# A change to a kernel

A Trainium2 kernel in raw Bass for eight cores. Each change is traced through the code before it is run; then its result is given, and at the end why.

## The inputs

From the reference program:

~~~python
D_MODEL = 1024
BATCH = 8
SEQ = 4096
DEPTH = 2
DEC_BATCH = 8
DEC_SEQ = 2048
PAST_LEN = 128
N_MEM = 256
D_FF = 4 * D_MODEL
CROSS_HEADS = 4
CROSS_HEAD_DIM = D_MODEL // CROSS_HEADS
S5_WIDTH = D_MODEL // 2
S5_GROUP = 16
S5_GROUPS = S5_WIDTH // S5_GROUP
S5_STATE = 64
SGU_WIDTH = D_MODEL // 2
SGU_HEADS = 4
SGU_HEAD_DIM = SGU_WIDTH // SGU_HEADS
SGU_CHUNK = 128
AB_IN = S5_WIDTH + 2 * SGU_WIDTH
AB_OUT = S5_WIDTH + SGU_WIDTH
POOL_WINDOWS = (2, 4, 8, 16)
POOL_GROUPS = len(POOL_WINDOWS)
POOL_GROUP_DIM = D_MODEL // POOL_GROUPS
N_EVEN = (DEPTH + 1) // 2
N_ODD = DEPTH // 2
EPS = 1e-6
kernel_name = "hybrid_s5_sgu_pool_macaron_encoder"
def setup_inputs(seed: int = 0) -> dict:
    key = jax.random.key(seed)
    keys = iter(jax.random.split(key, 48))
    f32 = jnp.float32
    def nrm(shape, scale):
        return jax.random.normal(next(keys), shape, f32) * scale
    def gain(shape):
        return 1.0 + 0.01 * jax.random.normal(next(keys), shape, f32)
    D, F, G, P, C = D_MODEL, D_FF, S5_GROUPS, S5_STATE, S5_GROUP
    inp = {}
    inp['x_prompt'] = nrm((BATCH, SEQ, D), 1.0)
    inp['x_sample'] = nrm((DEC_BATCH, DEC_SEQ, D), 1.0)
    inp['mem_prompt'] = nrm((BATCH, N_MEM, D), 1.0)
    inp['mem_sample'] = nrm((DEC_BATCH, N_MEM, D), 1.0)
    inp['ffn1_norm'] = gain((DEPTH, D))
    inp['ffn1_w_gate'] = nrm((DEPTH, D, F), D ** -0.5)
    inp['ffn1_w_up'] = nrm((DEPTH, D, F), D ** -0.5)
    inp['ffn1_w_down'] = nrm((DEPTH, F, D), F ** -0.5)
    inp['mix_norm'] = gain((DEPTH, D))
    inp['ab_w_in'] = nrm((N_EVEN, D, AB_IN), D ** -0.5)
    inp['s5_lambda_re'] = -0.5 + 0.01 * jax.random.normal(next(keys), (N_EVEN, 2, G, P), f32)
    inp['s5_lambda_im'] = (np.pi * jnp.arange(P, dtype=f32)
                           + 0.01 * jax.random.normal(next(keys), (N_EVEN, 2, G, P), f32))
    inp['s5_log_dt'] = jax.random.uniform(next(keys), (N_EVEN, 2, G), f32,
                                          minval=math.log(1e-3), maxval=math.log(1e-1))
    inp['s5_b_re'] = nrm((N_EVEN, 2, G, P, C), (2 * C) ** -0.5)
    inp['s5_b_im'] = nrm((N_EVEN, 2, G, P, C), (2 * C) ** -0.5)
    inp['s5_c_re'] = nrm((N_EVEN, 2, G, C, P), P ** -0.5)
    inp['s5_c_im'] = nrm((N_EVEN, 2, G, C, P), P ** -0.5)
    inp['s5_d'] = nrm((N_EVEN, S5_WIDTH), 1.0)
    inp['s5_w_glu'] = nrm((N_EVEN, S5_WIDTH, S5_WIDTH), S5_WIDTH ** -0.5)
    inp['sgu_norm_g'] = gain((N_EVEN, SGU_WIDTH))
    inp['sgu_norm_b'] = nrm((N_EVEN, SGU_WIDTH), 0.01)
    inp['sgu_w_s'] = nrm((N_EVEN, SGU_HEADS, SGU_CHUNK, SGU_CHUNK), SGU_CHUNK ** -0.5)
    inp['sgu_b_s'] = gain((N_EVEN, SGU_HEADS, SGU_CHUNK))
    inp['ab_w_out'] = nrm((N_EVEN, AB_OUT, D), AB_OUT ** -0.5)
    inp['pool_w'] = nrm((N_ODD, POOL_GROUPS, POOL_GROUP_DIM, POOL_GROUP_DIM), POOL_GROUP_DIM ** -0.5)
    inp['pool_scale'] = gain((N_ODD, D))
    inp['cross_norm'] = gain((DEPTH, D))
    inp['mem_norm'] = gain((DEPTH, D))
    inp['cross_w_q'] = nrm((DEPTH, D, D), D ** -0.5)
    inp['cross_w_kv'] = nrm((DEPTH, D, 2 * D), D ** -0.5)
    inp['cross_w_o'] = nrm((DEPTH, D, D), D ** -0.5)
    inp['ffn2_norm'] = gain((DEPTH, D))
    inp['ffn2_w_gate'] = nrm((DEPTH, D, F), D ** -0.5)
    inp['ffn2_w_up'] = nrm((DEPTH, D, F), D ** -0.5)
    inp['ffn2_w_down'] = nrm((DEPTH, F, D), F ** -0.5)
    inp['final_norm'] = gain((D,))
    return inp
~~~

## The kernel

This version passes the check below. Parts that the changes do not touch are left out, as marked.

~~~python
import math
import numpy as np
import concourse.bass as bass
import concourse.mybir as mybir
from concourse.bass_utils import run_bass_kernel_spmd
F32 = mybir.dt.float32
BF16 = mybir.dt.bfloat16
I32 = mybir.dt.int32
ALU = mybir.AluOpType
AF = mybir.ActivationFunctionType
AX = mybir.AxisListType
D = 1024
DT = 8
# ... lines 14 to 17 left out
NMEM = 256
NT = 1024
# ... lines 20 to 22 left out
RING = 16
HOLD = 8
XB = DT * XW * 4
HB = DT * NT * 2
# ... lines 27 to 29 left out
OFF_ACT = OFF_H1 + HB
NACT = 16
OFF_TMP = OFF_ACT + NACT * NT * 2
# ... lines 33 to 36 left out
TB = 16
S5C = dict(LR=0, LI=32, LDT=64, BR=96, BI=608, CR=1120, CI=1632, DL=2144, N=2176)
class Buf:
    __slots__ = ("w", "r")
    def __init__(self):
        self.w = None
        self.r = {}
# ... lines 44 to 56 left out
class KB:
    NS = 64
    def __init__(self, nc, sems):
# ... lines 60 to 63 left out
        for nm in ("pe", "act", "dve", "pool", "sp"):
# ... lines 65 to 67 left out
        self.gen = [self.new_dsem() for _ in range(16)]
# ... lines 69 to 114 left out
    def op(self, en, reads, writes, meth, **kw):
        if not self.live:
            return
        eng = self.E[en]
        self._waits(eng, reads, writes)
        eng.n += 1
        eng.prog.append(("i", meth, kw, eng.si, eng.n))
        self._commit(eng, (eng.si, eng.n), reads, writes)
    def group(self, en, reads, writes, calls):
        if not self.live:
            return
        eng = self.E[en]
        self._waits(eng, reads, writes)
        for (m, kw) in calls[:-1]:
            eng.prog.append(("i", m, kw, None, 0))
        eng.n += 1
        eng.prog.append(("i", calls[-1][0], calls[-1][1], eng.si, eng.n))
        self._commit(eng, (eng.si, eng.n), reads, writes)
    def dma(self, reads, writes, out, in_, dsem=None, q="sp", **kw):
        if not self.live:
            return
        eng = self.E[q]
        if dsem is None:
            dsem = self.gen[self.geni % len(self.gen)]
            self.geni += 1
        extra = [(dsem.si, dsem.count)] if dsem.count else []
        self._waits(eng, reads, writes, extra)
        dsem.count += 16
        eng.prog.append(("i", "dma_start", dict(out=out, in_=in_, **kw), dsem.si, dsem.count))
        self._commit(eng, (dsem.si, dsem.count), reads, writes)
# ... lines 145 to 156 left out
    def emit(self):
# ... lines 158 to 173 left out
        sl = self.semlist
        def replay(h, prog, attach=True):
            pend = []
            for it in prog:
# ... lines 178 to 189 left out
                ins = getattr(h, it[1])(**it[2])
                if pend:
                    ins._wait_ge(pend[-1][0], pend[-1][1])
                pend = []
                if it[3] is not None:
                    if it[3] in comp_si:
                        if (it[3], it[4]) in remap:
                            ins.then_inc(sl[it[3]], 1)
                    else:
                        ins.then_inc(sl[it[3]], 16)
# ... lines 200 to 248 left out
    for nm in VEC_NAMES:
# ... lines 250 to 277 left out
class Norm:
    def __init__(self, vname, xk, c, hk, on_done=None, gate=None, lag=16):
        self.vname, self.xk, self.c, self.hk = vname, xk, c, hk
        self.n = 0
        self.on_done, self.gate, self.lag = on_done, gate, lag
        self.on_part = None
class Prog:
    def __init__(self, NU, table):
        self.NU, self.table = NU, table
    def reset(self):
# ... lines 288 to 294 left out
        self.hver = {}
        self.sgi = self.sqi = self.rsi = self.pbi = 0
        self.bg_on = False
        self.dyb_b, self.xs_b = {}, {}
        self.smat_b = [Buf() for _ in range(16)]
# ... lines 300 to 305 stand in the diff
        self.xr_b = [Buf(), Buf()]
        self.xt_b = [Buf(), Buf()]
        self.wbf_b = [Buf() for _ in range(self.NU)]
        self.lnst_b = [Buf(), Buf()]
        self.kv_b = [Buf(), Buf()]
        self.ring_b = [Buf() for _ in range(RING)]
        self.psum_b = [Buf() for _ in range(8)]
        self.x_b = [[[Buf() for _ in range(2)] for _ in range(DT)] for _ in range(2)]
        self.xh_b = [Buf(), Buf()]
        self.h_b = [[[Buf() for _ in range(2)] for _ in range(DT)] for _ in range(2)]
        self.act_b = [[Buf() for _ in range(2)] for _ in range(NACT)]
        self.sq_b = [Buf() for _ in range(4)]
        self.rs_b = [Buf() for _ in range(3)]
        self.acc_b = [Buf(), Buf()]
        self.aopen = [None, None]
        self.sg_b = [Buf() for _ in range(4)]
        self.tb = [Buf() for _ in range(18)]
        self.yb_b = [[Buf() for _ in range(2)] for _ in range(4)]
        self.vln_b = [Buf() for _ in range(4)]
        self.c_b = Buf()
    def direct(self, upto):
        kb = self.kb
        while self.wissued < upto:
            k = self.wissued
            v, b = self.dst[k % len(self.dst)]
# ... lines 331 to 338 left out
    def direct_load(self):
        while self.dld < min(self.ndir, self.wissued + len(self.dst)):
            v, b = self.dst[self.dld % len(self.dst)]
            self.kb.dma([], [b], out=v, in_=self.wall[:, self.dld * 1024:(self.dld + 1) * 1024])
            self.dld += 1
    def direct_store(self, k):
        self.kb.dma([self.ring_b[k % RING]], [self.wbf_b[k]], out=self.wbf[:, k * 1024:(k + 1) * 1024],
                    in_=self.ring[:, k % RING, :])
    def wnext(self, name, idx):
# ... lines 348 to 350 left out
        if self.dry:
# ... lines 352 to 354 left out
        kb = self.kb
# ... lines 356 to 358 left out
        while self.wissued < limit:
# ... lines 360 to 366 left out
            s0 = j0 % RING
            p0 = pos[sched[j0]]
            self.bg_need(p0 + n)
            kb.dma([self.wbf_b[p0 + k] for k in range(n)], [self.ring_b[s0 + k] for k in range(n)],
                   out=self.ring[:, s0:s0 + n, :],
                   in_=self.wbf[:, p0 * 1024:(p0 + n) * 1024].rearrange("p (u n) -> p u n", u=n),
                   dsem=self.ring_d[s0])
            self.wissued = j1
        assert self.wissued > i
        return i
    def av(self, dt, off_bytes, dims):
# ... lines 378 to 383 stand in the diff
        assert self.dry or i < self.wissued <= i + RING, (i, self.wissued)
        return self.ring[:, i % RING, lo:lo + n]
    def rb(self, i):
        return self.ring_b[i % RING]
    def ps(self):
        i = self.psi % self.nbank
        self.psi += 1
        return self.psum[:, i, :], self.psum_b[i]
    def build(self):
        import contextlib
        nc = bass.Bass("TRN2", target_bir_lowering=False)
# ... lines 395 to 403 left out
        self.Dz = [nc.dram_tensor(f"Dz{q}", [4, 128, TB, n // TB], BF16) for q, n in enumerate((LP, LS))]
        self.Dg = [nc.dram_tensor(f"Dg{q}", [4, TB, 128, n // TB], BF16) for q, n in enumerate((LP, LS))]
# ... lines 406 to 411 left out
        with contextlib.ExitStack() as st:
            def sb(name, shape, dt):
                return st.enter_context(nc.sbuf_tensor(name, shape, dt))
            self.ar_bf = sb("arena", [128, ARENA // 2], BF16)
            self.ar_f32 = self.ar_bf.bitcast(F32)
            self.X = [self.av(F32, o, [[XW, DT], [1, XW]]) for o in (OFF_X0, OFF_X1)]
            self.H = [self.av(BF16, o, [[NT, DT], [1, NT]]) for o in (OFF_H0, OFF_H1)]
            self.act = self.av(BF16, OFF_ACT, [[NT, NACT], [1, NT]])
            self.ring = self.av(BF16, OFF_RING, [[1024, RING], [1, 1024]])
            self.sq = sb("sq", [128, 4, 512], BF16)
            self.rs = sb("rs", [128, 3, 512], F32)
            self.acc = sb("acc", [128, 2, 512], F32)
            self.sg = sb("sg", [128, 4, 512], BF16)
            self.vecs = sb("vecs_sb", [128, len(VEC_NAMES) * 8], F32)
            self.ones = sb("ones", [128, 128], BF16)
            self.epsc = sb("epsc", [128, 1], F32)
# ... lines 428 to 437 stand in the diff
            self.wst = self.av(BF16, OFF_TMP + 16384, [[1, 512]])
            self.bsr = self.av(BF16, OFF_TMP + 17408, [[1, 512]])
            self.ybt = self.av(BF16, OFF_TMP, [[NT, 4], [1, NT]])
            self.vlnt = self.av(BF16, OFF_TMP + 8192, [[512, 4], [1, 512]])
            self.psum = st.enter_context(nc.psum_tensor("psum", [128, 8, 512], F32))
            sems = [st.enter_context(nc.semaphore(f"s{i}")) for i in range(64)]
            self.kb = KB(nc, sems)
            self.ring_d = [self.kb.new_dsem() for _ in range(RING)]
            self.sched = []
            self.dry = True
            self.reset()
            self.body()
            self.order = list(dict.fromkeys(self.sched))
# ... lines 451 to 453 left out
            self.dry = False
# ... lines 455 to 463 left out
    def xc(self, xk, d, c):
        return self.X[xk][:, d, HALO + 512 * c:HALO + 512 * c + 512]
    def hc(self, hk, d, c):
        return self.H[hk][:, d, 512 * c:512 * c + 512]
    def inherit(self, bufs, olds):
        for o in olds:
            toks = list(o.r.items()) + ([o.w] if o.w is not None else [])
            for b in bufs:
                for (si, v) in toks:
                    if b.r.get(si, 0) < v:
                        b.r[si] = v
    def arow(self, r, c0=0, cn=NT):
# ... lines 476 to 480 left out
    def delay(self, n, fn):
        self.dq.append((self.mmc + n, fn))
# ... lines 483 to 510 left out
    def norm_add(self, nm, d):
        si = self.sqi % 4
        self.sqi += 1
        xb, xv = self.x_b[nm.xk][d][nm.c], self.xc(nm.xk, d, nm.c)
        a, ab = self.acc[:, nm.c, :], self.acc_b[nm.c]
        if nm.n == 0:
            assert self.aopen[nm.c] is None, (nm.vname, nm.c)
            self.aopen[nm.c] = nm
            self.kb.op("act", [xb], [ab], "activation", out=a, in_=xv, func=AF.Square)
        else:
            assert self.aopen[nm.c] is nm
            si = self.sqi % 4
            self.sqi += 1
            sv, sb = self.sq[:, si, :], self.sq_b[si]
            self.kb.op("act", [xb], [sb], "activation", out=sv, in_=xv, func=AF.Square)
            last = nm.n == DT - 1
            self.kb.op("pool", [ab, sb], [sb if last else ab], "tensor_tensor", out=sv if last else a, in0=a, in1=sv,
                       op=ALU.add)
        nm.n += 1
        if nm.n == DT:
            self.aopen[nm.c] = None
            self.delay(nm.lag, lambda: self.norm_mm(nm, si))
    def norm_mm(self, nm, si):
        pt, b = self.ps()
        self.kb.group("pe", [self.sq_b[si], self.c_b], [b],
                      [("matmul", dict(out=pt, lhsT=self.ones[:], rhs=self.sq[:, si, :], start=True, stop=True))])
        ri = self.rs_finish(pt, b, 512)
        self.delay(6, lambda: self.norm_apply(nm, ri))
    def rs_finish(self, pt, b, n):
        kb = self.kb
        ri = self.rsi
        self.rsi += 1
        kb.op("act", [b, self.c_b], [self.rs_b[ri % 3]], "activation", out=self.rs[:, ri % 3, 0:n], in_=pt[:, 0:n],
              func=AF.Ln, bias=self.epsc[:], scale=1.0 / D)
        kb.op("act", [self.rs_b[ri % 3]], [self.rs_b[ri % 3]], "activation", out=self.rs[:, ri % 3, 0:n],
              in_=self.rs[:, ri % 3, 0:n], func=AF.Exp, scale=-0.5)
        return ri
    def norm_apply(self, nm, ri, d0=0):
        if nm.gate is not None and not nm.gate():
            self.delay(8, lambda: self.norm_apply(nm, ri))
            return
        kb = self.kb
        assert self.rsi - ri <= 3, (nm.vname, ri, self.rsi)
        for d in range(d0, d0 + 2):
            xb = self.x_b[nm.xk][d][nm.c]
            if nm.hk is None:
                dst, dst_b = self.xc(nm.xk, d, nm.c), xb
            else:
                dst, dst_b = self.hc(nm.hk, d, nm.c), self.h_b[nm.hk][d][nm.c]
            kb.op("dve", [xb, self.c_b, self.rs_b[ri % 3]], [dst_b], "scalar_tensor_tensor",
                  out=dst, in0=self.xc(nm.xk, d, nm.c), scalar=self.vcol(nm.vname, d), in1=self.rs[:, ri % 3, :],
                  op0=ALU.mult, op1=ALU.mult)
        if nm.on_part is not None:
            nm.on_part(nm.c, d0)
        if d0 + 2 < DT:
            self.delay(8, lambda: self.norm_apply(nm, ri, d0 + 2))
            return
        if nm.hk is not None:
            self.hver[(nm.hk, nm.c)] = nm.vname
        if nm.on_done is not None:
            nm.on_done()
    def norms(self, vname, xk, hk, on_done=None, gate=None, lag=16):
        return [Norm(vname, xk, c, hk, None if on_done is None else (lambda c=c: on_done(c)), gate, lag)
                for c in range(2)]
    def x_add(self, pt, pb, xk, d, c, nm=None, scalar=None):
# ... lines 576 to 585 left out
        kb = self.kb
# ... lines 587 to 603 left out
    def ffn(self, which, layer, xk, hk, nm=None, on_x=None, bg=None, drain=True):
# ... lines 605 to 611 left out
        for hf in range(2):
            fs = list(range(16 * hf, 16 * hf + 16))
            if hf == 0:
                sl = [(self.wnext(f"{which}_gate{layer}", f), self.wnext(f"{which}_up{layer}", f)) for f in fs[:4]]
# ... lines 616 to 628 left out
            for d in range(DT):
                if hf == 1 and d >= 4:
                    continue
                sl = [self.wnext(f"{which}_down{layer}", d * 4 + 2 * hf + q) for q in range(2)]
# ... lines 633 to 643 left out
    def kv_gen(self, layer, seq, x1=False):
        kb = self.kb
# ... lines 646 to 654 left out
        kb.dma([], mfb, out=mfv, in_=srcv[:, :, seq * NMEM:(seq + 1) * NMEM])
        for _ in range(4):
            yield
        pt, pb = self.ps()
# ... lines 659 to 671 left out
        ri = self.rs_finish(pt, pb, NMEM)
# ... lines 673 to 687 left out
        for nb in range(2):
            sl = [self.wnext(f"wv{layer}", nb * 4 + q) for q in range(4)]
# ... lines 690 to 698 left out
        kb = self.kb
# ... lines 700 to 702 left out
        for mt in range(2):
# ... lines 704 to 710 left out
    def att_pv(self, hd, c, P, Pb):
        kb = self.kb
        pt, pb = self.ps()
        self.pe(pb, [([Pb[mt]], dict(out=pt, lhsT=self.ones[:], rhs=P[:, mt, :], start=(mt == 0), stop=(mt == 1)))
                     for mt in range(2)], [self.c_b])
        ri = self.rsi % 3
# ... lines 717 to 727 left out
    def cross(self, layer, xk, hk, nm, bg=None):
        kb = self.kb
# ... lines 730 to 742 left out
        sl = [self.wnext(f"wq{layer}", dt) for dt in range(DT)]
# ... lines 744 to 753 left out
        sl = [self.wnext(f"wo{layer}", dt) for dt in range(DT)]
# ... lines 755 to 764 left out
    def body(self):
        kb = self.kb
        kb.dma([], [self.c_b], out=self.vecs[:], in_=self.vecs_d.ap())
        kb.op("pool", [], [self.c_b], "memset", ap=self.ones[:], constant=1.0)
        kb.op("pool", [], [self.c_b], "memset", ap=self.epsc[:], constant=EPS)
        self.bg_init()
        seqs = [(1, LP, LS), (0, 0, LP)]
        tiles = [(sq_, t0, s0, sl) for (sq_, s0, sl) in seqs for t0 in range(s0, s0 + sl, NT)]
        for c in range(2):
            for d in range(0, DT, 4):
                self.load_c(self.xT, [], 0, tiles[0][1], c, d0=d, dn=4)
            if c == 0 and not self.dry:
                self.dst = [(self.av(F32, OFF_TMP + 4096 * k, [[1, 1024]]), Buf()) for k in range(3)]
                self.dst += [(v, Buf()) for v in self.kv32]
# ... lines 779 to 783 left out
    def load_c(self, src, src_b, xk, t0, c, q="sp", d0=0, dn=DT):
        srcv = src.ap().rearrange("(dt p) t -> p dt t", p=128)
        self.kb.dma(src_b, [self.x_b[xk][d][c] for d in range(d0, d0 + dn)],
                    out=self.X[xk][:, d0:d0 + dn, HALO + 512 * c:HALO + 512 * c + 512],
                    in_=srcv[:, d0:d0 + dn, t0 + 512 * c:t0 + 512 * c + 512], q=q)
    def store_c(self, dst, xk, t0, c, q="sp"):
        dstv = dst.ap().rearrange("(dt p) t -> p dt t", p=128)
        b = Buf()
        self.kb.dma([self.x_b[xk][d][c] for d in range(DT)], [b],
                    out=dstv[:, :, t0 + 512 * c:t0 + 512 * c + 512],
                    in_=self.X[xk][:, :, HALO + 512 * c:HALO + 512 * c + 512], q=q)
# ... lines 795 to 797 left out
    def norm0(self, c):
        kb = self.kb
        nm = Norm("ffn1_norm0", 0, c, 0)
        pt, pb = self.ps()
        for d in range(DT):
            si = self.sqi % 4
            self.sqi += 1
            sv, sb = self.sq[:, si, :], self.sq_b[si]
            kb.op("act", [self.x_b[0][d][c]], [sb], "activation", out=sv, in_=self.xc(0, d, c), func=AF.Square)
            kb.group("pe", [sb, self.c_b], [pb],
# ... lines 808 to 813 stand in the diff
        gen = self.setup_gen()
        self.xnow = [None, None]
        for ti, (sq_, t0, s0, sl) in enumerate(tiles):
            last = ti + 1 == len(tiles)
            nxt = tiles[(ti + 1) % len(tiles)][1]
            if ti == 1:
# ... lines 820 to 822 left out
            elif ti == 2:
                self.bg_mode(1)
                gen = self.s5_gen(1)
            elif ti == 3:
                self.bg_every = 2
            def normed(c, nxt=nxt, last=last):
                def ld():
# ... lines 830 to 853 stand in the diff
        kb = self.kb
        def step():
            if nn is not None:
                next(nn, None)
        sv = [self.wnext("win_v", q) for q in range(4)]
        sz = [self.wnext("win_a", mt) for mt in range(4)]
        if not self.dry:
            assert self.wissued >= self.ndir
            self.inherit([b for r in self.yb_b for b in r] + self.vln_b + self.tb, [b for _, b in self.dst])
        stb = self.lnst_b
        for c in range(2):
            self.need_h(hk, c, "mix_norm0")
            for j8 in range(4 * c, 4 * c + 4):
                pt, pb = self.ps()
                o = 128 * j8
                self.pe(pb, [([self.h_b[hk][kt][c]],
                              dict(out=pt, lhsT=self.H[hk][:, kt, o:o + 128],
# ... lines 871 to 875 left out
                kb.op("act", [pb], vgb, "activation", out=vg, in_=pt, func=AF.Gelu_apprx_tanh)
                kb.op("dve", vgb, [stb[c]], "bn_stats", out=st[:, 0:6], in_=vg)
                kb.op("dve", [stb[c]], [stb[c]], "bn_aggr", out=st[:, 6:8], in_=st[:, 0:6])
                if c == 1:
                    step()
# ... lines 881 to 888 stand in the diff
                    r = slice(4 * c, 4 * c + 4)
                    kb.op("act", [stb[c], self.c_b], [stb[c]], "activation", out=self.lnst[:, r, 8],
                          in_=self.lnst[:, r, 7], func=AF.Sqrt, bias=self.epsc[:], scale=1.0)
                    kb.op("dve", [stb[c]], [stb[c]], "reciprocal", out=self.lnst[:, r, 8], in_=self.lnst[:, r, 8])
                    for j8 in range(4 * c, 4 * c + 4):
                        vg, vgb = self.arow_f32(j8)
                        st = self.lnst[:, j8, :]
                        kb.op("dve", vgb + [stb[c]], vgb, "tensor_scalar", out=vg, in0=vg, scalar1=st[:, 6:7],
                              scalar2=st[:, 8:9], op0=ALU.subtract, op1=ALU.mult)
                        if c == 0:
                            self.vgain(j8)
        j0 = (t0 - s0) // TB
# ... lines 901 to 907 stand in the diff
        yb_done = Buf()
        self.dyb_b[t0] = yb_done
        for c in range(2):
            for mt in range(4):
                pt, pb = self.ps()
                self.pe(pb, self.mm_h(hk, c, su[mt], pt), [self.rb(su[mt])])
                kb.op("act", [pb], [self.act_b[12 + mt][c]], "activation", out=self.arow(12 + mt, c * 512, 512),
                      in_=pt, func=AF.Gelu_apprx_tanh)
                if not last:
                    step()
            for j8 in range(4 * c, 4 * c + 4):
                pt2, pb2 = self.ps()
                vln = self.vlnt[:, j8 % 4, :]
                items = [([], dict(out=pt2, lhsT=self.bl[0:8, 0:128], rhs=self.bsr[0:8, :], start=True, stop=False))]
                for hd in range(4):
                    cs = slice(hd * 128, hd * 128 + 128)
                    items.append(([self.vln_b[j8 % 4]], dict(out=pt2[:, cs], lhsT=vln[:, cs], rhs=self.wst[:, cs],
                                                             start=False, stop=hd == 3)))
                self.pe(pb2, items, [self.c_b])
                if c == 0:
                    self.vgain(j8 + 4)
                ybo = self.av(BF16, OFF_TMP + 256 * j8, [[NT, 4], [1, 128]])
                ubi = self.av(BF16, OFF_ACT + (12 * NT + 128 * j8) * 2, [[NT, 4], [1, 128]])
                kb.op("dve", [pb2] + [self.act_b[12 + r][c] for r in range(4)], [self.yb_b[r][c] for r in range(4)],
                      "tensor_tensor", out=ybo, in0=pt2.rearrange("p (a b) -> p a b", a=4), in1=ubi, op=ALU.mult)
                if not last:
                    step()
        kb.dma([self.yb_b[r][c] for r in range(4) for c in range(2)], [yb_done],
               out=self.Dyb.ap().rearrange("ct p t -> p ct t")[:, :, t0:t0 + NT], in_=self.ybt)
        while nn is not None and next(nn, 0) is None:
            pass
    def vgain(self, j8):
        vg, vgb = self.arow_f32(j8)
        self.kb.op("pool", vgb + [self.c_b], [self.vln_b[j8 % 4]], "tensor_tensor", out=self.vlnt[:, j8 % 4, :],
                   in0=vg, in1=self.gbt, op=ALU.mult)
    def load_mixin(self, sq_, t0, s0, q="sp"):
        kb = self.kb
        j0 = (t0 - s0) // TB
        for ct in range(4):
            kb.dma(self.dg_b[sq_][16 * ct:16 * ct + 16], self.h_b[0][ct],
                   out=self.av(BF16, OFF_H0 + ct * NT * 2, [[64, TB], [1, 64]]),
                   in_=self.Dg[sq_][ct].rearrange("t p j -> p t j")[:, :, j0:j0 + 64], q=q)
        kb.dma([self.dyb_b[t0]], [b for r in range(4, 8) for b in self.h_b[0][r]], out=self.H[0][:, 4:8, :],
               in_=self.Dyb.ap().rearrange("ct p t -> p ct t")[:, :, t0:t0 + NT])
        self.hver[(0, 0)] = self.hver[(0, 1)] = ("mixin", t0)
    def mix_c(self, t0, xk, nm, bg=None):
        kb = self.kb
        assert self.hver[(0, 0)] == ("mixin", t0)
        sl = [self.wnext("wglu", u) for u in range(2)]
        for c in range(2):
            for mt in range(4):
                pt, pb = self.ps()
                s = sl[mt // 2]
                self.pe(pb, [([self.h_b[0][kt][c]],
                              dict(out=pt.rearrange("p (t j) -> p t j", t=TB), lhsT=self.wt(s, (mt % 2) * 4 + kt),
                                   rhs=self.av(BF16, OFF_H0 + (kt * NT + 32 * c) * 2, [[64, TB], [1, 32]]),
# ... lines 964 to 967 left out
                kb.op("dve", [self.h_b[0][mt][c], self.sg_b[si]], [self.act_b[mt][c]], "tensor_tensor",
                      out=self.arow(mt, c * 512, 512).rearrange("p (j t) -> p j t", t=TB),
                      in0=self.av(BF16, OFF_H0 + (mt * NT + 15 * 64 + 32 * c) * 2, [[1, 32], [-64, TB]]),
                      in1=bass.AP(self.sg, si * 512 + 15 * 32, [[2048, 128], [1, 32], [-32, TB]]), op=ALU.mult)
                if bg is not None:
                    next(bg, None)
        sl = [self.wnext("wout", dt) for dt in range(DT)]
        for c in range(2):
            for dt in range(DT):
                pt, pb = self.ps()
                items = []
                for n, kt in enumerate((4, 5, 6, 7, 0, 1, 2, 3)):
                    rb = self.h_b[0][kt][c] if kt >= 4 else self.act_b[kt][c]
                    rhs = self.hc(0, kt, c) if kt >= 4 else self.arow(kt, c * 512, 512)
                    items.append(([rb], dict(out=pt, lhsT=self.wt(sl[dt], kt), rhs=rhs, start=(n == 0), stop=(n == 7))))
                self.pe(pb, items, [self.rb(sl[dt])])
                self.x_add(pt, pb, xk, dt, c, nm)
    def phase_c(self, tiles):
        kb = self.kb
        gen = self.s5_gen(0)
        for ti, (sq_, t0, s0, sl) in enumerate(tiles):
            nt = tiles[ti + 1] if ti + 1 < len(tiles) else None
            nx = None if nt is None else nt[1]
            self.mix_c(t0, 0, self.norms("cross_norm0", 0, 1), gen)
            self.cross(0, 0, 1, self.norms("ffn2_norm0", 0, 0), gen)
            sw = nt is not None and nt[0] != sq_
# ... lines 994 to 999 stand in the diff
                self.bg_every = 6
            if nx is not None:
                self.load_mixin(*nt[:3])
            def on_x(d, c, t0=t0, nx=nx):
                self.delay(8, lambda: self.swap_out(d, c, t0, nx))
            bg, dr = gen, False
            if nt is None:
                self.bg_flush()
                self.inherit([b for r in self.x_b[1] for b in r] + [self.xh_b[1]], self.x1_b)
                bg, dr = self.e_next(tiles, 0, True), True
            elif sw:
# ... lines 1011 to 1013 left out
    def swap_out(self, d, c, t0, nx):
        kb = self.kb
        cs = slice(512 * c, 512 * c + 512)
        b = Buf()
        kb.dma([self.x_b[0][d][c]], [b], out=self.xs[d * 128:(d + 1) * 128, t0 + 512 * c:t0 + 512 * c + 512],
               in_=self.xc(0, d, c))
        self.xs_b[(t0, c, d)] = b
        if nx is not None:
            self.delay(24, lambda: kb.dma([self.xs_b[(nx, c)]], [self.x_b[0][d][c]], out=self.xc(0, d, c),
                                          in_=self.xs[d * 128:(d + 1) * 128, nx + 512 * c:nx + 512 * c + 512]))
    def load_halo(self, xk, t0, seq0, seqlen):
        kb = self.kb
        X = self.X[xk]
        lo = max(t0 - HALO, seq0)
        hi = min(t0 + NT + HALO, seq0 + seqlen)
        srcv = self.xs.ap().rearrange("(dt p) t -> p dt t", p=128)
        allx = [b for r in self.x_b[xk] for b in r] + [self.xh_b[xk]]
        if lo > t0 - HALO:
            kb.op("pool", [], allx, "memset", ap=X[:, :, 0:HALO], constant=0.0)
        if hi < t0 + NT + HALO:
            kb.op("pool", [], allx, "memset", ap=X[:, :, HALO + NT:XW], constant=0.0)
        src_b = [self.xs_b[(t, c, d)] for t in (t0 - NT, t0, t0 + NT) for c in range(2) for d in range(DT)
                 if (t, c, d) in self.xs_b and seq0 <= t < seq0 + seqlen]
        kb.dma(src_b, allx, out=X[:, :, HALO + (lo - t0):HALO + (hi - t0)], in_=srcv[:, :, lo:hi])
        return lo > t0 - HALO, hi < t0 + NT + HALO
    def e_load(self, tiles, i):
        if i < len(tiles):
            sq_, t0, s0, sl = tiles[i]
            self.e_edge[i] = self.load_halo((i + 1) % 2, t0, s0, sl)
    def e_next(self, tiles, i, kv):
        kb = self.kb
        wins = (2, 4, 8, 16)
        xk, hp, hcx = (i + 1) % 2, i % 2, 1 - i % 2
        X = self.X[xk]
# ... lines 1048 to 1060 left out
        for q, (c0, cn) in enumerate(((0, 512), (512, 512), (1024, XW - 1024))):
            a, ab = xn[:, 0:cn], xnb
            for dt in range(DT):
# ... lines 1064 to 1069 left out
                sv, sb = self.sq[:, si, 0:cn], self.sq_b[si]
                kb.op("act", allx, [sb], "activation", out=sv, in_=xv, func=AF.Square)
                last = dt == DT - 1
# ... lines 1073 to 1114 left out
        nm = self.norms("cross_norm1", xk, hcx, gate=lambda: self.gu_done)
        sl = [self.wnext("wpool", u) for u in range(2)]
        for c in range(2):
            for do in range(DT):
                gi, mt = do // 2, do % 2
# ... lines 1120 to 1129 left out
        kb = self.kb
        self.e_load(tiles, 1)
        for i, (sq_, t0, s0, sl) in enumerate(tiles):
# ... lines 1133 to 1153 left out
    def small_setup(self):
        kb = self.kb
        tmp = self.av(F32, OFF_H1, [[1, 2048]])
        tb = Buf()
        kb.dma([], [tb], out=tmp, in_=self.sgup_d.ap())
# ... lines 1159 to 1167 left out
        kb.dma([], [tb2], out=l8[4:8, :], in_=bass.AP(self.sgup_d, 1024, [[128, 4], [1, 128]]))
        kb.dma([], [tb2], out=r8[0:4, :], in_=self.sgup_d[0:4, 1536:2048])
        for _ in range(5):
            yield
        kb.op("dve", [tb], [self.c_b], "tensor_copy", out=self.wst, in_=tmp[:, 0:512])
        kb.op("dve", [tb], [self.c_b], "tensor_copy", out=self.gbt, in_=tmp[:, 512:1024])
        kb.op("dve", [tb2], [self.c_b], "tensor_copy", out=self.bl[0:8, 0:128], in_=l8[0:8, :])
        yield
        yield
        pt, pb = self.ps()
        kb.group("pe", [tb2, self.c_b], [pb], [("matmul", dict(out=pt[0:8, :], lhsT=e8, rhs=self.wst, start=True, stop=True))])
# ... lines 1179 to 1182 left out
        kb.op("dve", [tb2], [self.c_b], "tensor_tensor", out=self.bsr[0:8, :].rearrange("p (a b) -> p a b", a=4), in0=ra[0:8],
              in1=rb[0:8], op=ALU.add)
        self.inherit([b for r in self.h_b[1] for b in r], [tb2])
        self.inherit([b for r in self.h_b[1] for b in r], [tb])
    def bg_init(self):
        self.bg_k = self.bgi = self.bgo = 0
        self.bgp = self.bg_done = 0 if self.dry else self.ndir
# ... lines 1190 to 1192 left out
    def bg_mode(self, m):
        self.bg_idle()
        if m is None:
            self.bg_cfg = None
            return
# ... lines 1198 to 1204 stand in the diff
            o, ni, n = ((0, 3, 2), (20480, 2, 1))[m]
            ins = [(self.av(F32, OFF_X1 + o + k * n * 4096, [[1, n * 1024]]), Buf()) for k in range(ni)]
            o += ni * n * 4096
            self.inherit(self.kv_b, self.kv_own)
        outs = [(self.av(BF16, OFF_X1 + o + k * n * 2048, [[1, n * 1024]]), Buf()) for k in range(2)]
        new = [b for _, b in ins + outs]
        self.inherit(new, self.x1_b)
        self.x1_b = self.x1_b + new
        self.bg_cfg = (ins, outs, n)
        self.bgi = self.bgo = 0
    def bg_one(self, load=True):
        if self.dry:
            return
        kb = self.kb
        ins, outs, n = self.bg_cfg
        ld, ct = self.bg_ld, self.bg_ct
        nc_, ns_ = len(ld), len(ct)
        if load and self.bgp < self.NU:
            v, b = ins[self.bgi % len(ins)]
# ... lines 1224 to 1226 left out
            kb.dma([], [b], out=v[:, 0:k * 1024], in_=self.wall[:, p * 1024:(p + k) * 1024])
            ld.append((v, b, p, k))
        if nc_:
# ... lines 1230 to 1232 left out
            kb.op("act", [b], [wb], "copy", out=w[:, 0:k * 1024], in_=v[:, 0:k * 1024])
            ct.append((w, wb, p, k))
        if ns_:
            w, wb, p, k = ct.pop(0)
            kb.dma([wb], [self.wbf_b[p + q] for q in range(k)], out=self.wbf[:, p * 1024:(p + k) * 1024],
                   in_=w[:, 0:k * 1024])
            self.bg_done = p + k
    def bg_step(self):
        self.bg_k += 1
        if self.bg_k % self.bg_every == 0 and not self.dry and self.bg_done < self.NU:
# ... lines 1243 to 1246 left out
    def bg_idle(self):
        while self.bg_ld or self.bg_ct:
            self.bg_one(False)
# ... lines 1250 to 1252 left out
    def setup_gen(self):
        kb = self.kb
        C = S5C
        off = [OFF_X1]
# ... lines 1257 to 1270 left out
        kb.dma([], [b_p5], out=f(o_p5, [[1, C["N"]]]), in_=self.s5p_d.ap())
        for _ in self.small_setup():
# ... lines 1273 to 1370 left out
        off[0] = o_scr
# ... lines 1372 to 1378 left out
        def dve_set(gp, d, nm):
# ... lines 1380 to 1385 left out
            if nm == "Q":
                xr, xi = [f(o_p5 + 4 * (C[q] + dg * 16), [[0, n], [1, 16]]) for q in ("CR", "CI")]
                xb, ob = [b_p5], b_Q[d]
                outr, outi = f(o_Q[d][0], dX), f(o_Q[d][1], dX)
            else:
                xr, xi = [f(q + 4 * dg * 16, [[0, n], [1, 16]]) for q in (o_bbr, o_bbi)]
# ... lines 1392 to 1458 left out
    def s5_gen(self, sq_):
        kb = self.kb
        J = (LP, LS)[sq_] // TB
# ... lines 1462 to 1493 left out
        def load_o(gp):
            k = mi[0] % 2
            mi[0] += 1
            kb.dma([self.sq_b5[gp]], [mb[k][0]], out=MA[k][:, 0:1024], in_=self.SQ[gp])
            for gpar in range(2):
                for ks in range(2):
                    src = bass.AP(self.Kd, (2 * gp + gpar) * 16 * 496 + 8 * ks * 16, [[16, 8], [496, 16], [1, 256]])
                    c0 = 1024 + (gpar * 2 + ks) * 256
                    kb.dma([self.kd_b[gp]], [mb[k][1 + gpar * 2 + ks]], out=MA[k][:, c0:c0 + 256], in_=src)
            return k
        for h in range(2):
            kn = load_a(8 * h)
            us = [load_u(8 * h + i) for i in range(NU_ - 1)]
            yield
            for i in range(8):
# ... lines 1509 to 1513 left out
                if sq_:
                    yield
                m, ku = MA[k], us[i]
                for d in range(2):
                    pt, pb = self.ps()
                    calls = []
                    for gpar in range(2):
                        for ri in range(2):
                            for ks in range(2):
                                c0 = (((d * 2 + ks) * 2 + ri) * 2 + gpar) * 64
                                calls.append(("matmul", dict(out=pt[gpar * 64:gpar * 64 + 64, ri * J:(ri + 1) * J],
                                                             lhsT=m[:, c0:c0 + 64], rhs=U[ku][:, ks, gpar, :],
                                                             start=(ks == 0), stop=(ks == 1))))
                    kb.group("pe", ub[ku] + [mb[k][0]], [pb], calls)
                    kb.op("act", [pb], [shb, shh], "copy", out=SH[:, d, :, i, :],
                          in_=pt[:, 0:2 * J].rearrange("p (r j) -> p r j", r=2))
                yield
            A1, A2 = [bass.AP(self.lam16, w * 32 + 8 * h, [[128, 128], [64, 2], [16, 2], [1, 8]]) for w in range(2)]
            v3 = [[16, 2], [8, 2], [1, 8]]
            T1, T2 = [bass.AP(self.xt, 32 * w, [[64, 128]] + v3) for w in range(2)]
            for k in range(J):
# ... lines 1535 to 1543 stand in the diff
                else:
                    kb.op("pool", [xpb, self.c_b], [self.xt_b[0]], "tensor_tensor", out=T1, in0=A1, in1=Xp, op=ALU.mult)
                    kb.op("pool", [xpb, self.c_b], [self.xt_b[1]], "tensor_tensor", out=T2, in0=A2, in1=Xs, op=ALU.mult)
                    kb.op("pool", self.xt_b, [self.xt_b[0]], "tensor_tensor", out=T1, in0=T1, in1=T2, op=ALU.add)
                    kb.op("pool", [self.xt_b[0], shb], [xb], "tensor_tensor", out=X, in0=T1, in1=Sj, op=ALU.add)
                if k % 4 == 3:
                    j0, s0 = k - 3, 32 * (sl - 3)
                    for d in range(2):
# ... lines 1552 to 1558 stand in the diff
            us = [load_u(8 * h + i) for i in range(NU_ - 1)]
            yield
            for i in range(8):
                gp = 8 * h + i
                k = kn
# ... lines 1564 to 1567 left out
                if sq_:
                    yield
                m, gk, ku = MA[k], i % 2, us[i]
                for gpar in range(2):
                    g = 2 * gp + gpar
                    ps_ = slice(gpar * 64, gpar * 64 + 64)
                    pt, pb = self.ps()
                    calls = []
                    for mt in range(2):
                        def mm(a, b, lhsT, rhs, st, sp, mt=mt):
                            calls.append(("matmul", dict(out=pt[:, mt * J + a:mt * J + b], lhsT=lhsT, rhs=rhs, start=st, stop=sp)))
                        for ks in range(2):
                            c0 = 1024 + (gpar * 2 + ks) * 256 + mt * 128
                            mm(0, J, m[:, c0:c0 + 128], U[ku][:, ks, gpar, :], ks == 0, False)
                        for d in range(2):
                            for ri in range(2):
                                c0 = (d * 2 + ri) * 256 + mt * 128
                                a, b, e = (1, J, 0) if d == 0 else (0, J - 1, 1)
                                mm(a, b, m[ps_, c0:c0 + 128], SH[ps_, d, ri, i, e:e + J - 1], False, d == 1 and ri == 1)
                    kb.group("pe", ub[ku] + mb[k] + [shb, shh], [pb], calls)
                    kb.op("act", [pb], [gb[gk][gpar]], "activation", out=G[gk][:, gpar, :, :],
                          in_=pt[:, 0:2 * J].rearrange("p (m j) -> p m j", m=2), func=AF.Gelu_apprx_tanh)
                    for mt in range(2):
                        dst = bass.AP(self.Dg[sq_], ((g // 8 * TB + 8 * mt) * 128 + g % 8 * 16) * J,
                                      [[128 * J, 8], [J, 16], [1, J]])
                        kb.dma([gb[gk][gpar]], [self.dg_b[sq_][g * 2 + mt]], out=dst, in_=G[gk][:, gpar, mt, :])
                yield
# ... lines 1595 to 1604 left out
        for nm, n in ((f"wq{i}", 8), (f"wk{i}", 8), (f"wv{i}", 8), (f"wo{i}", 8)):
            table[nm] = base
            base += n
    for nm, n in (("win_a", 8), ("win_v", 4), ("wglu", 2), ("wout", 8), ("wpool", 2)):
# ... lines 1609 to 1627 left out
def kernel(**inp):
# ... lines 1629 to 1631 left out
    in_maps, _, _ = make_inputs(inp, order)
# ... lines 1633 to 1636 left out
~~~

## The check

Each version is built for the chip and then run in the instruction-level simulator with its race detector on. The run must end, and the outputs must be finite and agree with the reference within bounds. A version can fail by a data race, a semaphore race, a deadlock, NaN or inf, wrong values, a read of memory that it has not written, or a refusal by the build. The simulator fills memory that was never written with NaN and refuses most reads of bytes that still belong to an earlier tile.

## Change 1, to the kernel above

~~~diff
--- before.py
+++ after.py
@@ -300,6 +300,7 @@
         self.kd_b = [Buf() for _ in range(16)]
         self.sq_b5 = [Buf() for _ in range(16)]
         self.kv_own = []
+        self.sqx_b = [Buf() for _ in range(DT)]
         self.dz_b = [[], []]
         self.dg_b = [[Buf() for _ in range(64)] for _ in range(2)]
         self.x1_b = []
@@ -378,6 +379,8 @@
         if dt == F32:
             return bass.AP(self.ar_f32, off_bytes // 4, [[ARENA // 4, 128]] + dims)
         return bass.AP(self.ar_bf, off_bytes // 2, [[ARENA // 2, 128]] + dims)
+    def xrv(self, off, dims):
+        return self.av(F32, OFF_TMP + 15360 + 4 * off, dims)
     def wt(self, i, k):
         return self.wr(i, k * 128, 128)
     def wr(self, i, lo, n):
@@ -428,10 +431,10 @@
             self.kvm = sb("kvm", [128, 4096], BF16)
             self.ktb = bass.AP(self.kvm, 0, [[4096, 128], [NMEM, DT], [1, NMEM]])
             self.vvb = bass.AP(self.kvm, 2048, [[4096, 128], [D, 2], [1, D]])
+            self.sqx = bass.AP(self.kvm, 0, [[4096, 128], [512, DT], [1, 512]])
             self.kv32 = [bass.AP(self.kvm.bitcast(F32), 1024 * k, [[2048, 128], [1, 1024]]) for k in range(2)]
             self.lam16 = sb("lam16", [128, 2, 2, 32], F32)
             self.lnst = sb("lnst", [128, 8, 12], F32)
-            self.xr = sb("xr", [128, 8, 32], F32)
             self.xt = sb("xt", [128, 2, 32], F32)
             self.gbt = self.av(F32, OFF_TMP + 12288, [[1, 512]])
             self.bl = self.av(BF16, OFF_TMP + 14336, [[1, 512]])
@@ -808,6 +811,7 @@
                      [("matmul", dict(out=pt, lhsT=self.ones[:], rhs=sv, start=(d == 0), stop=(d == DT - 1)))])
         self.norm_apply(nm, self.rs_finish(pt, pb, 512))
     def phase_a(self, tiles):
+        kb = self.kb
         self.norm0(0)
         self.flush()
         self.delay(24, lambda: self.norm0(1))
@@ -830,24 +834,40 @@
                     self.load_c(self.xs if last else self.xT, [self.xs_b[(nxt, c)]] if last else [], 0, nxt, c, "act")
                     self.xnow[c] = nxt
                 self.delay(24, ld)
-            nm = self.norms("mix_norm0", 0, 1, normed, lag=22)
+            nm = self.norms("mix_norm0", 0, 1, normed)
             def on_x(d, c, t0=t0):
                 if d == DT - 1:
                     self.delay(24, lambda: self.store_a(t0, c))
             self.ffn("ffn1", 0, 0, 0, nm, on_x, gen, last or ti == 1)
+            if ti == 0 and not self.dry:
+                self.inherit(self.sqx_b, [b for _, b in self.dst[3:]])
+            elif ti == 1:
+                self.bg_idle()
+                self.inherit(self.sqx_b, self.kv_own)
             if last:
                 self.bg_on = False
                 self.bg_mode(None)
+                self.inherit(self.kv_b, self.kv_own + self.sqx_b)
                 self.load_mixin(*tiles[0][:3], q="act")
                 nn = self.kv_gen(0, tiles[0][0], True)
             else:
                 def gen_n(nxt=nxt):
-                    for nm in self.norms("ffn1_norm0", 0, 0, lag=28):
+                    for nm in self.norms("ffn1_norm0", 0, 0):
                         while self.xnow[nm.c] != nxt:
                             yield
                         for d in range(DT):
-                            self.norm_add(nm, d)
-                            yield
+                            kb.op("act", [self.x_b[0][d][nm.c]], [self.sqx_b[d]], "activation", out=self.sqx[:, d, :],
+                                  in_=self.xc(0, d, nm.c), func=AF.Square)
+                            if d % 2:
+                                yield
+                        yield
+                        pt, pb = self.ps()
+                        kb.group("pe", self.sqx_b + [self.c_b], [pb],
+                                 [("matmul", dict(out=pt, lhsT=self.ones[:], rhs=self.sqx[:, d, :], start=(d == 0),
+                                                  stop=(d == DT - 1))) for d in range(DT)])
+                        ri = self.rs_finish(pt, pb, 512)
+                        self.delay(6, lambda nm=nm, ri=ri: self.norm_apply(nm, ri))
+                        yield
                 nn = gen_n()
             self.mix_a(sq_, t0, s0, 1, nn, last)
     def mix_a(self, sq_, t0, s0, hk, nn, last):
@@ -881,8 +901,8 @@
             for mt in range(4):
                 pt, pb = self.ps()
                 self.pe(pb, self.mm_h(hk, c, sz[mt], pt), [self.rb(sz[mt])])
-                zo = self.av(BF16, OFF_ACT + ((8 + mt) * NT + 32 * c) * 2, [[1, 32], [64, TB]])
-                kb.op("act", [pb], [self.act_b[8 + mt][c]], "copy", out=zo, in_=pt.rearrange("p (j s) -> p j s", s=TB))
+                zo = self.av(BF16, OFF_ACT + ((8 + mt) * NT + 32 * c) * 2, [[64, TB], [1, 32]])
+                kb.op("act", [pb], [self.act_b[8 + mt][c]], "copy", out=zo, in_=pt.rearrange("p (j s) -> p s j", s=TB))
                 if c == 1:
                     step()
                 if mt == 1:
@@ -901,7 +921,7 @@
         for ct in range(4):
             zb = Buf()
             self.dz_b[sq_].append(zb)
-            self.delay(4 + 36 * ct, lambda ct=ct, zb=zb: kb.dma(
+            self.delay(4 + 30 * ct if last else 108 + 36 * ct, lambda ct=ct, zb=zb: kb.dma(
                 self.act_b[8 + ct], [zb], out=self.Dz[sq_][ct][:, :, j0:j0 + 64],
                 in_=self.av(BF16, OFF_ACT + (8 + ct) * NT * 2, [[64, TB], [1, 64]])))
         su = [self.wnext("win_a", 4 + mt) for mt in range(4)]
@@ -994,6 +1014,7 @@
             self.ffn("ffn2", 0, 0, 0, self.norms("ffn1_norm1", 0, 1), None, gen, sw)
             if sw:
                 gen = None
+                self.inherit(self.tb, self.xr_b)
                 self.inherit(self.tb, self.u3_b)
                 self.bg_mode(0)
                 self.bg_on = True
@@ -1198,7 +1219,7 @@
         if m == 2:
             ins = [(v, Buf()) for v in self.kv32]
             if not self.dry:
-                self.inherit([b for _, b in ins], [b for _, b in self.dst[3:]])
+                self.inherit([b for _, b in ins], [b for _, b in self.dst[3:]] + self.sqx_b)
             self.kv_own = [b for _, b in ins]
             o, n = 29184, 1
         else:
@@ -1535,9 +1556,9 @@
                 jf, jb = k, J - 1 - k
                 Sj = self.av(BF16, OFF_X1 + 2 * jf, [[16 * J + jb - jf, 2], [8 * J, 2], [J, 8]])
                 sl, pl = k % 8, (k - 1) % 8
-                X = bass.AP(self.xr, 32 * sl, [[256, 128]] + v3)
-                Xp = bass.AP(self.xr, 32 * pl, [[256, 128]] + v3)
-                Xs = bass.AP(self.xr, 32 * pl + 8, [[256, 128], [16, 2], [-8, 2], [1, 8]])
+                X = self.xrv(32 * sl, v3)
+                Xp = self.xrv(32 * pl, v3)
+                Xs = self.xrv(32 * pl + 8, [[16, 2], [-8, 2], [1, 8]])
                 xb, xpb = self.xr_b[sl // 4], self.xr_b[pl // 4]
                 if k == 0:
                     kb.op("pool", [shb], [xb], "tensor_copy", out=X, in_=Sj)
@@ -1552,7 +1573,7 @@
                         ja, sp = (j0, 1) if d == 0 else (J - 1 - j0, -1)
                         kb.op("act", [xb], [shh], "copy",
                               out=self.av(BF16, OFF_X1 + 2 * (d * 16 * J + ja), [[8 * J, 2], [J, 8], [sp, 4]]),
-                              in_=bass.AP(self.xr, s0 + 16 * d, [[256, 128], [8, 2], [1, 8], [32, 4]]))
+                              in_=self.xrv(s0 + 16 * d, [[8, 2], [1, 8], [32, 4]]))
                 if k % 2 == 1:
                     yield
             kn = load_o(8 * h)
~~~

### Trace

1. The hunks, in order.
 - `reset`: `sqx_b`, eight new Bufs.
 - `xrv`: an fp32 view of the arena at `OFF_TMP + 15360`.
 - `build`: `sqx` is a BF16 view over `kvm`, eight columns of 512; the tensor `xr` (1 KiB per partition) is removed.
 - `phase_a`: `kb` is defined; `lag=22` becomes the default 16; `sqx_b` inherits from `dst[3:]` after tile 0's ffn, and from `kv_own` after a `bg_idle()` at tile 1; on the last tile `kv_b` inherits `kv_own + sqx_b`; `gen_n` squares into `sqx` and sums with eight matmuls.
 - `mix_a`: `zo` and its input swap loop order; the Dz delays change.
 - `phase_c`: `tb` inherits `xr_b` at the sequence switch.
 - `bg_mode(2)`: its inputs also inherit `sqx_b`.
 - `s5_gen`: X, Xp, Xs and the copy's input go through `xrv`.

2. Size of `sqx`. `kvm` is [128, 4096] BF16, and 8 × 512 = 4096 elements, so the view fits exactly. `kv32[0]` covers BF16 elements 0..2047 (`sqx` columns 0..3) and `kv32[1]` covers 2048..4095. `ktb` and `vvb` are the same memory.

3. Place of `xrv`. Its range is OFF_TMP + 15360 .. +16384, 256 fp32 words. Neighbours: `gbt` 12288..14336; `bl` at 14336, 512 BF16 = 1024 bytes, ending 15360; `wst` from 16384. The kilobyte is exactly the gap among these. `ybt` ends at 8192 and `vlnt` at 8192 + 4096 = 12288. Alignment: 15360 is a multiple of 4.

4. Does the setup weight staging reach it? `dst` has three entries at OFF_TMP + 4096k, ending 12288. Those do not reach 15360. Closed.

5. Who else uses OFF_TMP + 15360? `self.tb` has 18 Bufs, and `self.inherit(self.tb, self.xr_b)` is issued at the switch, beside the older `self.inherit(self.tb, self.u3_b)`, so `u3_b` belongs to an S5 buffer in the same area. Where U lives in `s5_gen` is in left-out lines. The old code's inherit of `tb` from `u3_b` shows a third U buffer in the tmp area. U per buffer: `U[ku][:, ks, gpar, :]` has 2·2·J BF16; for J = 256 (4096/16) that is 2048 bytes. Its offset is left out. In the region OFF_TMP it could be anywhere; the printed lines do not set it.

6. When does `s5_gen` write `xrv`? `gen = self.s5_gen(1)` is set in phase A at `ti == 2`, and `s5_gen(0)` in phase C. In phase A, mix_a uses `bl`, `wst`, `gbt`, `vlnt`, `ybt`, none overlapping 15360..16384. The first user of 15360..16384 after the switch is phase E via `tb`. `gen = None` follows at `sw`, after the ffn with drain `sw` true, so the S5 generator is finished before the inherit. Every xr access is committed by then: writes on `xr_b` by Pool, reads by Pool with `xpb` and by ACT with `[xb]`. Closed for `tb`.

7. Does the inherit carry pool and ACT tokens? `inherit` takes `o.r` items and `o.w`, and puts them in `b.r`; a writer of `tb` then waits on all. But phase A's `self.inherit(... + self.tb, [dst])` shows `tb` also used as setup area; that runs at every tile and only adds tokens. Is `tb` written in phase A or small_setup? `small_setup` uses OFF_H1 with local `tb`. Fine.

8. Address forms for `xrv`: X is `[[16,2],[8,2],[1,8]]` at 32·sl; Xs starts 32·pl + 8 with step -8 on the second dim, reading 8..15 then 0..7, inside the slot; slot 7 reaches word 255. ACT read: s0 = 32(sl-3) + 16d with sl = 3 or 7, so s0 = 0 or 128; the largest is 128+16+8+7+96 = 255. The partition step of the arena is handled by `av`. First read: k = 0 copies into slot 0, k = 1 reads slot 0. No NaN read.

9. Cross-tile dependency on slots: `xr_b[sl // 4]` as before, two Bufs covering words 0..127 and 128..255. Unchanged.

10. `gen_n` for tile 0. The first `sqx` writes: `sqx_b[d]` inherited `dst[3:]`, which were readers/writers of `kv32` in the setup conversion. The inherit is after `self.ffn(...)`, before `mix_a` steps `nn`. mix_a asserts `self.wissued >= self.ndir` only after `sv`, `sz` are fetched, which happens inside `mix_a`, after the inherit. Could the direct path still use `kv32` after the inherit?

11. `direct_load` issues loads up to `min(ndir, wissued + len(dst))`, and `direct(upto)` converts. `wnext` calls with limit look-ahead run during the ffn. `ndir` is likely the number of units used by tile 0 up to some point. If `sv`/`sz` fetching still converts via `dst[3]` or `dst[4]`, those tokens come after the inherit. The assert holds after `sz` is fetched, so the last direct units may be win_v and win_a. Those would read `kv32` after the inherit, and the tokens on `sqx_b` would be stale. The corresponding `tb`/`yb` inherit is after the assert, inside mix_a, which suggests direct work up to there.

12. Look-ahead: `wnext` has a `limit`, and `wr` asserts `i < self.wissued <= i + RING`, with RING = 16. During the ffn, the last down loop's units are fetched; units ahead up to HOLD = 8 or RING may be issued. The last ffn fetches for hf = 1 are left-out lines. `sv` is 4 units and `sz` 4, making 8 ahead. Whether `ndir` exceeds `wissued` at the inherit depends on lines 348 to 358 and 451 to 463, left out. `bg_init` sets `bgp = ndir`, so background starts after direct ones.

13. Would stale tokens really race? A late direct conversion reads `kv32` in some engine, then gen_n's ACT squares write `sqx`. The squares start with c == 1 steps, `self.xnow[c] != nxt` first, so later by many ops. If the late conversion ran on ACT, the load DMA precedes it by its own wait. If on DVE or Pool, bn_stats, need_h and later chains may order it only through other waits. The engine of the conversion is left out. This suspicion remains open but unshown.

14. Tile 1: `bg_mode(2)` inside `ti == 1` (lines 820 to 822 left out) would put background inputs on `kv32` with inheritance of `sqx_b` read by tile 0's matmuls. Then `gen_n` of tile 1 needs the background off `kv32`: `self.bg_idle()` drains `bg_ld` and `bg_ct`, and `sqx_b` inherits `kv_own`. Does the background start again on `kv32` during mix_a of tile 1? `bg_one` via `bg_step` loads into `ins` whenever `bg_on` and `bg_k % bg_every == 0`. `bg_idle` empties the lists; nothing printed sets `bg_on` False at tile 1.

15. So in mix_a(1), is `bg_step` called with mode 2 still set? `wnext` calls `bg_need`, and a left-out line calls `bg_step`. At `ti == 2` `bg_mode(1)` moves the inputs to OFF_X1. The order of `bg_mode(2)` is the question: `gen` at ti = 0 and 1 is `setup_gen`, which occupies OFF_X1 upward, and mode 2 uses `o = 29184` for outs there. If mode 2 is turned on at ti == 1 it covers ffn1 of tile 1, and continues in mix_a(1) until tile 2. The hunk's `bg_idle` then only drains a moment; later loads into `kv32` wait on `b` of `kv_own`, whose tokens do not include tile 1's `sqx` writes.

16. Does `bg_idle` itself stop stepping? Lines 1250 to 1252 follow it; the loop `while self.bg_ld or self.bg_ct: self.bg_one(False)` is printed, and it touches neither `bg_on` nor `bg_cfg` here. The left-out lines 1250 to 1252 seem another function such as `bg_flush` or `bg_need`. Lines 1243 to 1246 follow the condition in `bg_step`. A stop could only come from the conversion finishing (`bg_done < NU`) or from the ffn-only placement of `bg_step`, the latter left out.

17. If `bg_step` sits in the ffn's unit loop, mix_a is free of it. `bg_need(p0 + n)`, called in `wnext` for wbf units, would call `bg_one` when `bg_done` lags; in mix_a(1) the units fetched repeat tile 0's, all below `ndir`, hence already done. But look-ahead in scheduling order near the end of mix_a(1) fetches tile 2's ffn1, also done.

18. Last tile: `bg_mode(None)` idles, then `kv_b` inherits `kv_own + sqx_b`; `kv_gen` writes K and V after sqx's last matmul readers. Earlier at ti == 2 `bg_mode(1)` inherits only `kv_own` into `kv_b`; the added line covers `sqx`. Tiles 2..: `sqx_b` re-used against itself. Closed.

19. `gen_n` arithmetic and progress: four yields of squares, then the group, per c about 6 steps, 12 in all; fewer than the 16 before. `d` in the list comprehension is local. Squares BF16 into fp32 PSUM, start on d = 0 and stop on 7. `norm_apply` delayed 6; c = 0's `rs` and c = 1's pass the `rsi - ri <= 3` assert: norm_apply's chain spans 6 + 24 counts, with one other rs at most between. `sqx_b` WAR for c = 1 against c = 0's matmul is tracked.

20. Layout of `zo`: out `[[64,16],[1,32]]` with input rearranged to p, s, j, both 16 × 32; before, `[[1,32],[64,16]]` with p, j, s. Same element map. Dz delays: `108 + 36·3 = 216` counts after; the read of `act_b[8 + ct]` registers when it is emitted.

21. Are rows 8..11 rewritten before 216 counts? mix_a afterwards does 32 + 40 matmuls ≥ 72; next tile's ffn writes all 16 act rows. Gate/up for row 8 come after 8 f × 2 c × 2 × 8 = 256 matmuls. If `mmc` counts matmuls, mix_a's su loop alone gives 8·8 + 8·5 = 104, plus 256 before row 8. ct = 0 fires at 108, ct = 3 at 216 < 360. Rows 8..11 are not overwritten earlier. On the last tile the delays are shorter. `load_u` needs `dz_b` from earlier tiles only; S5 for sequence 1 starts in tile 2's ffn at `ti == 2`, where `Dz` of tile 1 could be emitted late: from 108 + 108 = 216 after tile 1's `sz`, about 112 matmuls into tile 2's ffn. `load_u` reads Dz through `dz_b[1]`, whose `zb` gets its writer only at emission.

22. LS = 2048 gives two tiles of sequence 1 (ti = 0, 1), then `s5_gen(1)` at ti == 2. Its first load, `load_u(0)`, runs at the first `next(gen)`, before any yield. It reads channels of ct = gp // 4 presumably, ct = 0 first. Groups: 32 groups of 16 channels, 8 per ct, so gp 0..3 are ct 0. Under the new delay ct = 0 of tile 1 is emitted 108 counts after the mix_a point, while the old one was 4. After that point in mix_a(1): c loop, 2·(4·8 + 4·5) = 104 matmuls if counted individually. So the count at mix_a's end is 104 < 108; four more matmuls in ffn emit ct 0, before `gen` is stepped if `gen` steps after each f (32 matmuls). ct 1 at 144, ct 2 at 180, ct 3 at 216; the i loop advances gp by one per two yields with `sq_`, and reaching gp = 4 takes many steps. The constants 108 and 36 fit this.

23. Weighing. The address maps, slots, `xrv` neighbours, zo layout and last-tile inheritance all close. The riskiest new access is gen_n's write of `sqx` over `kv32`, closed by the three inherits plus `bg_idle()` as far as printed; a data race there is possible only through left-out staging lines. The forecast is a pass, with a data race as the chief alternative.

Verdict before the run: it passes the check (chance of passing: 66 in 100).

### Result

The version failed with a data race.

~~~text
RaceCondition: Single-core race (core 0)
WRITE(kvm) without proper synchronization with prior op READ(kvm) which is Pool instruction #134, but this WRITE is only synchronized with Pool instructions through #133.
Prior Instruction I-60263 :  PL TensorCopy wait:S[s58]>=256 out=[dt.bfloat16@arena_set+66816:[[91648, 128], [1, 1024]]] in=[dt.float32@kvm_set+1024:[[2048, 128], [1, 1024]]]  update:S[s60]++1
Current Instruction I-47173 : ACT Activation out=[dt.bfloat16@kvm_set+2048:[[4096, 128], [1, 512]]] in=[dt.float32@arena_set+4168:[[45824, 128], [1, 512]], 0, 1, 0] func=ActivationFunctionType.Square 
  Fil
~~~

## Trying a fix

Step 11 names this fault. Pool #134 reads `kv32[1]` (`kvm_set+1024`) and is likely a direct conversion after the early inherit; the ACT Square writes `sqx` column 4, synchronized only through #133. The inherit belongs after `assert self.wissued >= self.ndir`. The message is cut after `Fil`.

~~~diff
--- before.py
+++ after.py
@@ -840,7 +840,5 @@
                     self.delay(24, lambda: self.store_a(t0, c))
             self.ffn("ffn1", 0, 0, 0, nm, on_x, gen, last or ti == 1)
-            if ti == 0 and not self.dry:
-                self.inherit(self.sqx_b, [b for _, b in self.dst[3:]])
-            elif ti == 1:
+            if ti == 1:
                 self.bg_idle()
                 self.inherit(self.sqx_b, self.kv_own)
@@ -880,5 +878,5 @@
         if not self.dry:
             assert self.wissued >= self.ndir
-            self.inherit([b for r in self.yb_b for b in r] + self.vln_b + self.tb, [b for _, b in self.dst])
+            self.inherit([b for r in self.yb_b for b in r] + self.vln_b + self.tb + self.sqx_b, [b for _, b in self.dst])
         stb = self.lnst_b
         for c in range(2):
~~~

After the assert no direct unit remains, and `gen_n` is stepped only later in `mix_a`, so every Square carries the last `dst` tokens. The added waits point to earlier work and should close no cycle. The remaining risk is a second fault that this one hid: in tile 1 the background may load `kv32` again after `bg_idle()`, as step 15 fears, depending on left-out lines. A pass remains the likelier result. Chance of passing: 72 in 100.

The patched version passed the check.

The run confirms that the race on `kvm` is gone under the check; the patched version was not run on a chip. The patch cures the fault and keeps the whole change. It takes in slightly more order than `sqx` needs, the tokens of `dst[0:3]`, and repeats at every tile. The name direct conversion for Pool #134 stays a reading of left-out lines. The run raised no error over the background loads of tile 1.

## Why change 1 failed

The deciding rule is the code's `inherit`: it copies only the tokens that exist when it runs. Later ones land on the `dst` Bufs and do not reach `sqx_b` before tile 0's squares.

Before the change `gen_n` squared through `norm_add` into `acc` and `sq`, guarded by `acc_b` and `sq_b`, and did not touch `kvm`. The printed reuse of `kv32` after the direct work was `bg_mode(2)`, likely called at tile 1, when every direct token existed.

The Trainium skill's architecture page says the engines run in parallel and order only through semaphores, so a chip could convert overwritten weights (not run).

The trace in hindsight. Step 23 went wrong: it called the write "closed by the three inherits plus `bg_idle()`", although steps 11 to 13 had raised exactly this fault and left it open. Step 11 even noted that the older inherit stands after the assert, then took that as a hint that direct work lasts that long without drawing the conclusion.

The printed evidence was the order itself: the new snapshot precedes `sv` and `sz`, while the older inherit of the same `dst` Bufs waits for `assert self.wissued >= self.ndir`. Step 12 counted eight units and omitted the four of `su`, which look-ahead may convert before `gen_n`'s squares. Step 13 leaned on lateness, which orders nothing by itself.

Step 21 gives "32 + 40 matmuls" and then 64 + 40 = 104; the second count is right.

Step 15's other suspicion, background loads after `bg_idle()` at tile 1, concerns lines that the patched version leaves as they were, and its run raised no error there.

To carry over. When a new view reuses a staging buffer and takes its dependencies by copying tokens, check that the copy runs after the last operation on the old view has been issued, look-ahead fetches included, or that something else orders the later ones before the new view's first write. An existing copy from the same buffers, placed behind an assert, can show where that point is.
